# A change to a kernel

A Trainium2 kernel in raw Bass. Each change is traced through the code before it is run; then its result is given, and at the end why.

## The inputs

From the reference program:

~~~python
D_MODEL = 1024
BATCH = 1
SEQ = 256
DEPTH = 2
HEAD_DIM = 64
N_HEADS_A = 4
N_HEADS_B = 4
N_HEADS_C = 4
N_HEADS_D = 4
WA = N_HEADS_A * HEAD_DIM
WB = N_HEADS_B * HEAD_DIM
WC = N_HEADS_C * HEAD_DIM
WD = N_HEADS_D * HEAD_DIM
MIX_WIDTH = WA + WB + WC + WD
DIFF_HALF = HEAD_DIM // 2
Q_BLOCK = 128
MOBA_BLOCK = 256
MOBA_TOPK = 3
DSA_Q_RANK = 128
DSA_KV_RANK = 128
IDX_HEADS = 4
IDX_DIM = 64
DSA_TOPK_MAX = 256
T5_BUCKETS = 32
T5_MAX_DIST = 128
N_BIAS_HEADS = N_HEADS_A + N_HEADS_B + N_HEADS_D
D_FF = 2816
CONV_WIDTH = 3
EPS = 1e-6
NEG = -1e30
SPLIT_SIZES = (WA, WA, WA,
               WB, WB, WB,
               WC, WC, WC, N_HEADS_C, WC,
               DSA_Q_RANK, DSA_KV_RANK, IDX_DIM, IDX_HEADS)
IN_COLS = sum(SPLIT_SIZES)
kernel_name = "hybrid_parallel_heads_diff_moba_fox_dsa_convffn"
_drawn_inputs = setup_inputs
def setup_inputs(seed: int = 0) -> dict:
    key = jax.random.key(seed)
    ks = jax.random.split(key, 20)
    f32 = jnp.float32
    def nrm(k, shape, scale):
        return jax.random.normal(k, shape, f32) * scale
    return {
        "x": nrm(ks[0], (BATCH, SEQ, D_MODEL), 1.0),
        "c": nrm(ks[1], (BATCH, D_MODEL), 1.0),
        "w_ada": nrm(ks[2], (DEPTH, D_MODEL, 6 * D_MODEL), D_MODEL ** -0.5),
        "b_ada": nrm(ks[3], (DEPTH, 6 * D_MODEL), 0.02),
        "norm1_gain": 1.0 + nrm(ks[4], (DEPTH, D_MODEL), 0.02),
        "w_in": nrm(ks[5], (DEPTH, D_MODEL, IN_COLS), D_MODEL ** -0.5),
        "f_bias": 2.0 + nrm(ks[6], (DEPTH, N_HEADS_C), 0.5),
        "diff_lambda": nrm(ks[7], (DEPTH, 4, DIFF_HALF), 0.1),
        "diff_subln_gain": 1.0 + nrm(ks[8], (DEPTH, HEAD_DIM), 0.02),
        "w_dq_up": nrm(ks[9], (DEPTH, DSA_Q_RANK, WD), DSA_Q_RANK ** -0.5),
        "w_didx_q": nrm(ks[10], (DEPTH, DSA_Q_RANK, IDX_HEADS * IDX_DIM), DSA_Q_RANK ** -0.5),
        "w_dkv_up": nrm(ks[11], (DEPTH, DSA_KV_RANK, 2 * WD), DSA_KV_RANK ** -0.5),
        "w_out": nrm(ks[12], (DEPTH, MIX_WIDTH, D_MODEL), MIX_WIDTH ** -0.5),
        "t5_table": nrm(ks[13], (T5_BUCKETS, N_BIAS_HEADS), 0.5),
        "norm2_gain": 1.0 + nrm(ks[14], (DEPTH, D_MODEL), 0.02),
        "w_ffn_up": nrm(ks[15], (DEPTH, D_MODEL, 2 * D_FF), D_MODEL ** -0.5),
        "ffn_conv_w": nrm(ks[16], (DEPTH, CONV_WIDTH, 2 * D_FF), CONV_WIDTH ** -0.5),
        "ffn_conv_b": nrm(ks[17], (DEPTH, 2 * D_FF), 0.02),
        "w_ffn_down": nrm(ks[18], (DEPTH, D_FF, D_MODEL), D_FF ** -0.5),
        "final_gain": 1.0 + nrm(ks[19], (D_MODEL,), 0.02),
    }
def setup_inputs(seed=0):
    import zlib
    import numpy as np
    out = dict(_drawn_inputs(seed))
    spreads = {}
    factors = {'norm1_gain': 4.199,
     'diff_lambda': 3.941,
     'diff_subln_gain': 7.942,
     'norm2_gain': 2.919,
     'ffn_conv_b': 3.515,
     'final_gain': 2.887}
    for name, (base, spread) in spreads.items():
        noise = np.random.default_rng([zlib.crc32(name.encode()), seed]).standard_normal(out[name].shape)
        drawn = base * np.exp(spread * noise) if base else spread * noise
        out[name] = __import__('jax').numpy.asarray(drawn.astype(out[name].dtype))
    for name, factor in factors.items():
        out[name] = (out[name] * factor).astype(out[name].dtype)
    return out
~~~

## The kernel

This version passes the check below. Parts that the changes do not touch are left out, as marked.

~~~python
import math
from contextlib import ExitStack
import concourse.bass as bass
import numpy as np
from concourse import mybir
F32 = mybir.dt.float32
F32R = mybir.dt.float32r
ACT = mybir.ActivationFunctionType
ALU = mybir.AluOpType
AX = mybir.AxisListType
P = 128
EPS = 1e-6
BIG = 1e30
TAKEN = -3e38
D_MODEL, SEQ, DEPTH, D_FF = 1024, 256, 2, 2816
HEAD, HALF, HEADS = 64, 32, 4
GROUP = HEADS * HEAD
KT = D_MODEL // P
TT = SEQ // P
UC = 256
FT = D_FF // P
STEPS = FT // 2
BUCKETS, T5_MAX = 32, 128
TOPK = min(256, SEQ // 4)
REPEAT = 32
C_FC = 9 * GROUP
IN_COLS = C_FC + HEADS + GROUP + 2 * P + HEAD + HEADS
TAIL = IN_COLS - C_FC
T_GC, T_LAT = HEADS, HEADS + GROUP
T_KIDX = T_LAT + 2 * P
T_WIDX = T_KIDX + HEAD
IN_UNITS = [("tail", 512, TAIL - 512), ("tail", 256, 256), ("tail", 0, 256)]
NARROW = TAIL - 512
IN_UNITS += [(what, g, UC) for g in range(3) for what in "qkv"]
NI = len(IN_UNITS)
NO = D_MODEL // UC
PER_LAYER = NI + NO + 3 * STEPS
RAW = 3
MAPS = [(0, h, c) for h in range(4) for c in range(2)] + [(g, h, 0) for g in (1, 2, 3) for h in range(4)]
NM = len(MAPS)
SCALE = [HALF ** -0.5, HEAD ** -0.5, HEAD ** -0.5, HEAD ** -0.5]
V_BADA, V_N1, V_N2, V_CB = 0, 48, 56, 64
V_W0, V_W1 = 128, 128 + 2 * FT
V_W2, V_FIN = 256, 256 + 2 * FT
VROWS = [64 + 2 * FT, 4 * FT, 2 * FT + KT]
def bucket_rows():
    y = np.arange(384)
    dist = SEQ - 1 - y
    exact = BUCKETS // 2
    d = np.maximum(dist, 0)
    ratio = np.maximum(d, 1).astype(np.float32) / np.float32(exact)
    large = exact + (np.log(ratio) / np.float32(math.log(T5_MAX / exact)) * np.float32(BUCKETS - exact)).astype(np.int32)
    bucket = np.where(d < exact, d, np.minimum(large, BUCKETS - 1))
    rows = np.zeros((BUCKETS + 1, 384), np.float32)
    rows[bucket, y] = dist >= 0
    rows[BUCKETS] = dist < 0
    return rows
NA = 6 * D_MODEL // UC
SETUP_ADA = NA // 3
PAIR_FROM = [SETUP_ADA, NA // 2]
PAIR_TO = NA - 4
GAP_PAIRS = {1: [(0, PAIR_TO), (0, PAIR_TO + 2)], 2: [(1, SETUP_ADA), (1, SETUP_ADA + 2)],
             3: [(1, PAIR_TO), (1, PAIR_TO + 2)]}
GAP_BANKS = {1: (5, 6), 2: (3, 2), 3: (5, 6)}
GAP_BANK = {p: b for n in GAP_PAIRS for p, b in zip(GAP_PAIRS[n], GAP_BANKS[n])}
MLP_STEPS = [(1, 3, 5, 7), ()]
LAG = 2
def mlp_ada(l, j):
    if j not in MLP_STEPS[l]:
        return []
    first = 2 * MLP_STEPS[l].index(j)
    return [("ada", l + 1, u) for u in (first, first + 1)]
def gap_units(n):
    return [("ada", l, u + half) for l, u in GAP_PAIRS.get(n, []) for half in range(2)]
def direct_units():
    units = [("ada", 0, u) for u in range(SETUP_ADA)]
    for l in range(DEPTH):
        for e in layer_schedule(l):
            if e[0] == "latents":
                units.append(("dsa", l, 0))
            elif e[0] == "pair":
                units += [("ada", e[1], e[2]), ("ada", e[1], e[2] + 1)]
        units += gap_units(2 * l + 1)
        for j in range(STEPS):
            units += mlp_ada(l, j)
        units += gap_units(2 * l + 2)
    return units
def layer_schedule(l):
    s = []
    pairs = [("pair", l, u) for u in range(PAIR_FROM[l], PAIR_TO, 2)]
    early, late = (pairs[:2], pairs[2:]) if l == 0 else ([], pairs)
    gap = GAP_PAIRS.get(2 * l, [])
    turning = []
# ... lines 94 to 96 left out
    def next_pair():
        turning.append(late.pop(0))
        s.append(turning[0])
    def turn_pair():
        if turning:
            s.append(("pair_turn",) + turning.pop()[1:])
    def values(ms):
        for m in ms:
            s.append(("values", m))
            if m % 4 == 3:
                s.append(("heads", m // 4))
            if m == 7:
                s.append(("subln", 0))
            if m == 9:
                s.append(("subln_end", 0))
    def maps(n):
        nonlocal scored, turned
        for m in scored:
            s.append(("probs", m))
        values(turned)
        turned = scored
        scored = list(range(at[0], min(at[0] + n, NM)))
        at[0] += len(scored)
        if scored:
            s.append(("scores", scored[0]))
        for m in scored:
            s.append(("softmax", m))
# ... lines 124 to 126 left out
    s += early[0:1]
    s += [("split_hi", 3), ("latents_norm", 0), ("split_lo", 3), ("unit", 2, 0, 4)]
    s += [("pair_turn",) + e[1:] for e in early[0:1]] + [("pair_turn",) + p for p in gap[0:1]]
    s += early[1:2]
    s += [("unit", 2, 4, KT), ("evac", 2), ("latents", 0)]
    s += [("pair_turn",) + e[1:] for e in early[1:2]] + [("pair_turn",) + p for p in gap[1:2]]
    s += [("split_hi", 4), ("split_lo", 4)]
    s += [("split_hi", 5), ("split_lo", 5), ("forget", 0)]
    for i in range(3, NI):
        s.append(("unit", i, 0, KT // 2))
# ... lines 137 to 144 left out
        if i == 5:
            s += [("index", 2), ("index", 3)]
        s.append(("split_hi", i + RAW))
        if i >= 5:
            maps(2)
        if i != NI - 1:
            s.append(("split_lo", i + RAW))
        if i >= 5:
            s += choose[:2 if i in (6, 7) else 1]
            choose = choose[2 if i in (6, 7) else 1:]
    s.append(("turn", 0))
    maps(2)
    s.append(("split_lo", NI + 2))
    s.append(("unit", NI, 0, 2))
    turn_pair()
# ... lines 160 to 168 left out
    assert not late and not turning
    for i in range(NI, NI + NO):
        s.append(("unit", i, 6 if i < NI + 3 else 0, KT))
        if i + RAW < NI + NO + 2:
            s.append(("split_hi", i + RAW))
        s.append(("resid", i - NI))
        if i + RAW < NI + NO + 2:
            s.append(("split_lo", i + RAW))
    s.append(("mean", NO - 1))
    return s
def trunk(nc, x, c, w_ada, b_ada, norm1_gain, w_in, f_bias, diff_lambda, diff_subln_gain, w_dq_up,
          w_didx_q, w_dkv_up, w_out, t5_table, norm2_gain, w_ffn_up, ffn_conv_w, ffn_conv_b,
          w_ffn_down, final_gain, buckets, out):
    DIRECT = direct_units()
    DSLOTS = 4
# ... lines 184 to 186 left out
    with ExitStack() as ctx:
        def sb(name, shape, dt=F32):
            return ctx.enter_context(nc.sbuf_tensor(name, shape, dt))
        def sem(name):
            return ctx.enter_context(nc.semaphore(name))
        bank = [ctx.enter_context(nc.psum_tensor(f"bank{i}", [P, 512], F32)) for i in range(8)]
# ... lines 193 to 241 left out
        toeplitz = nc.dram_tensor("toeplitz", (3 * HEADS, REPEAT, 384), F32, kind="Internal").ap()
# ... lines 243 to 286 left out
        unit_used = sem("unit_used")
# ... lines 288 to 355 left out
        def unit_no(l, i):
            return PER_LAYER * l + i
        def vector_rows(l, t):
            return 2 * FT if (l, t) == (1, 2) else VROWS[t]
        def wait_raw(eng, n):
            eng.wait_ge(raw_in[n % RAW], 16 * (n // RAW + 1))
        def wait_used(eng, a):
            if DIRECT[a][1:] in sum_no and DIRECT[a][0] == "ada":
                eng.wait_ge(ada_summed, sum_no[DIRECT[a][1:]] + 1)
            else:
                eng.wait_ge(direct_used, product_no[DIRECT[a]] + 1)
        def direct_value(a):
            return 16 * sum(3 if DIRECT[b][0] == "dsa" else 1 for b in range(a % DSLOTS, a + 1, DSLOTS))
        def unit_bank(i):
            return bank[i % 2 if i < NI else i - NI]
        def pair_bank(l, u):
            if l == 0 and u < SETUP_ADA:
                return bank[(6, 1)[u // 2 % 2]]
            return bank[GAP_BANK.get((l, u), 7)]
        def ada_no(l, u):
            return NA * l + u
        def unit_width(i):
            return IN_UNITS[i][2] if i < NI else UC
        def down_part(ct):
            return bank[2][:, 0:SEQ] if ct == KT - 1 else bank[3 + ct // 2][:, (ct % 2) * SEQ:(ct % 2 + 1) * SEQ]
        def out_part_of(ct):
            return bank[4][:, 0:SEQ] if ct == KT - 1 else bank[ct // 2][:, (ct % 2) * SEQ:(ct % 2 + 1) * SEQ]
        def early_tiles(n):
            return 3 if n and n % 2 == 0 else 4
        def adds_before(n):
            return sum(early_tiles(m) - 1 for m in range(n))
        def unit_shape(i):
            return KT * unit_width(i)
# ... lines 389 to 408 left out
        SC = HEADS + NM
# ... lines 410 to 415 left out
        NT = len(turn_order)
# ... lines 417 to 427 left out
        def wait_turned(eng, l, n, slack=0):
            kind, k = freed_by[n]
            if kind == "act":
                eng.wait_ge(pt_act, act_frees * l + k)
            elif kind == "dve":
                eng.wait_ge(pt_dve, dve_frees * l + k)
            else:
                eng.wait_ge(turn_lo, 4 * l + k + 1)
        block = ctx.enter_context(nc.Block())
        @block.sync
        def _(sp):
            def rows(t, first, src, n):
                sp.dma_start(rows_in[first:first + n, :, t, :], src.rearrange("l (r n) -> r l n", n=P)).then_inc(
                    rows_sem[min(t, 1)], 16)
            def load_direct(a):
# ... lines 443 to 468 left out
            def load_mlp(l, o, what, j):
                n = unit_no(l, NI + NO + o)
                sp.wait_ge(lo_done, n - RAW + 1)
                dst = raw[n % RAW]
                if what == "down":
                    src = w_ffn_down[l, j * UC:(j + 1) * UC, :].rearrange("(f p) n -> p f n", p=P)
                    dst = dst[:, :].rearrange("p (f n) -> p f n", f=2)
                else:
                    c0 = j * UC + (D_FF if what == "value" else 0)
                    src = w_ffn_up[l].rearrange("(k p) n -> p k n", p=P)[:, :, c0:c0 + UC]
                    dst = dst[:, :].rearrange("p (k n) -> p k n", k=KT)
                sp.dma_start(dst, src).then_inc(raw_in[n % RAW], 16)
            def load_bias():
                sp.wait_ge(toep_out, 16)
                for q in range(0, P, REPEAT):
                    sp.dma_start(bias[q:q + REPEAT, :, :],
                                 bass.AP(tensor=toeplitz.tensor, offset=P - 1 - q,
                                         ap=[[384 - 1, REPEAT], [384 * REPEAT, 3 * HEADS], [1, SEQ]])).then_inc(
                        bias_in, 16)
# ... lines 488 to 584 left out
            def inverse_root(n):
                pool.wait_ge(ms_inv, n + 1)
                nc.gpsimd.tensor_tensor(root[:, :], root[:, :], minus_half[:, :], ALU.pow).then_inc(rooted, 1)
            def sum_squares(n):
                for k in range(1, early_tiles(n)):
                    pool.wait_ge(squares, KT * n + k + 1)
                    if k > 1:
                        pool.wait_ge(pair_summed, adds_before(n) + k - 1)
                    nc.gpsimd.tensor_tensor(wide[:, 0, :], wide[:, 0, :], wide[:, k, :], ALU.add).then_inc(
                        pair_summed, 1)
# ... lines 595 to 642 left out
        def _(pe):
            def product3(dst, lhs, rhs, first, last, check=False):
                (lh, ll), (rh, rl) = lhs, rhs
                pe.matmul(dst, lh, rh, start=first, stop=False, skip_group_check=check)
                pe.matmul(dst, lh, rl, start=False, stop=False, skip_group_check=check)
                return pe.matmul(dst, ll, rh, start=False, stop=last, skip_group_check=check)
            def ada_half(l, u, half, free):
                if free:
                    pe.wait_ge(mod_ready, free)
                a = direct_at[("ada", l, u + half)]
                pe.wait_ge(direct_in[a % DSLOTS], direct_value(a))
                w = direct[a % DSLOTS][:, :].rearrange("p (k n) -> p k n", k=KT)
                for i in range(2):
                    for g in range(4):
                        k = 4 * i + g
                        mm = pe.matmul(pair_bank(l, u)[32 * g:32 * g + 32, half * UC:(half + 1) * UC], cond[:, k, :],
                                       w[:, k, :], start=(i == 0), stop=(i == 1))
                mm.then_inc(direct_used, 1)
            def ada(l, u):
                free = max(u - 2, 0) if l == 0 and u < SETUP_ADA else ada_no(l, u)
                for half in range(2):
                    ada_half(l, u, half, free)
            def ada_turn(l, u):
                pe.wait_ge(ada_rows, pair_no[(l, u)] + 1)
                for ct in range(4):
                    mm = pe.transpose(pair_bank(l, u)[:, ct * P:(ct + 1) * P], ada_row[:, ct * P:(ct + 1) * P], ident[:, :])
                mm.then_inc(ada_turned, 2)
            def ada_columns(l, u, n):
                pe.wait_ge(mod_ready, ada_no(l, u))
                pe.wait_ge(ada_summed, sum_no[(l, u)] + n)
                for ct in range(2 * n):
                    c0 = (u % 2) * UC + ct * P
                    mm = pe.matmul(bank[7][:, ct:ct + 1], ada_row[:, c0:c0 + P], ones[:, 0:1], start=True, stop=True)
                mm.then_inc(ada_turned, n)
                turned[0] = ada_no(l, u + n)
            turned = [SETUP_ADA]
            def mean_part(n, tiles):
                for k in tiles:
                    if k == 0:
                        pe.wait_ge(pair_summed, adds_before(n + 1))
                    else:
                        pe.wait_ge(squares, KT * n + k + 1)
                    for t in range(TT):
                        mm = pe.matmul(bank[7][:, t:t + 1], wide[:, k, t * P:(t + 1) * P], mean_w[:, :],
                                       start=(k == early_tiles(n) and t == 0), stop=(k == KT - 1),
                                       skip_group_check=True)
                return mm
            def mean_early(n):
                if n:
                    pe.wait_ge(mod_ready, turned[0])
                mean_part(n, list(range(early_tiles(n), KT - 2)) + [0])
            def mean_late(n):
                mean_part(n, (KT - 2, KT - 1)).then_inc(ms_ready, 1)
            def mean_of(n):
                mean_early(n)
                mean_late(n)
            def spread(n):
                pe.wait_ge(rooted, n + 1)
                for t in range(TT):
                    mm = pe.matmul(rstd[:, t * P:(t + 1) * P], root[:, t:t + 1].to_broadcast([P, P]), ident[:, :],
                                   start=True, stop=True, skip_group_check=True)
                mm.then_inc(rstd_ready, 1)
            def mean_square(n):
                (first, second) = GAP_PAIRS[n]
                free = ada_no(*first)
                mean_early(n)
                ada_half(*first, 0, free)
                mean_late(n)
                ada_half(*first, 1, free)
                spread(n)
                ada_half(*second, 0, free)
                ada_half(*second, 1, free)
            def unit_product(l, i, bk, wait_act=None, k0=0, k1=KT):
                n = unit_no(l, i)
                pe.wait_ge(lo_done, n + 1)
                width = unit_width(i) if i < NI else UC
                wh = w_hi[n % RAW][:, 0:KT * width].rearrange("p (k n) -> p k n", k=KT)
                wl = w_lo[n % RAW][:, 0:KT * width].rearrange("p (k n) -> p k n", k=KT)
                if width < P:
                    for k in range(k0, k1):
                        if wait_act is not None:
                            pe.wait_ge(act_lo_ready, wait_act + k + 1)
                        mm = product3(bk[0:width, 0:SEQ], (wh[:, k, :], wl[:, k, :]), (act_hi[:, k, :], act_lo[:, k, :]),
                                      k == 0, k == KT - 1)
                    return mm
                token_rows = i < NI and IN_UNITS[i][0] in ("tail", "v")
                for k in range(k0, k1):
                    for t in range(2):
                        if wait_act is not None and t == 0:
                            pe.wait_ge(act_lo_ready, wait_act + k + 1)
                        s = slice(t * P, (t + 1) * P)
                        if token_rows:
                            mm = product3(bk[:, t * width:(t + 1) * width],
                                          (act_hi[:, k, s], act_lo[:, k, s]), (wh[:, k, :], wl[:, k, :]),
                                          k == 0 and t == 0, k == KT - 1, True)
                        else:
                            mm = product3(bk[:, t * SEQ:(t + 1) * SEQ], (wh[:, k, s], wl[:, k, s]),
                                          (act_hi[:, k, :], act_lo[:, k, :]), k == 0 and t == 0, k == KT - 1, True)
                return mm
            def last_out_unit(l):
                n = unit_no(l, NI + NO - 1)
                pe.wait_ge(lo_done, n + 1)
                wh = w_hi[n % RAW][:, :].rearrange("p (k n) -> p k n", k=KT)
                wl = w_lo[n % RAW][:, :].rearrange("p (k n) -> p k n", k=KT)
                for b, c in ((3, 0), (4, 1)):
                    s = slice(c * P, (c + 1) * P)
                    for k in range(KT):
                        mm = product3(bank[b][:, 0:SEQ], (wh[:, k, s], wl[:, k, s]), (act_hi[:, k, :], act_lo[:, k, :]),
                                      k == 0, k == KT - 1)
                    mm.then_inc(unit_used if c else first_half, 1)
            def turn_rows(b, c0, l, t):
                n = vector_rows(l, t)
                return pe.transpose(bank[b][:, c0:c0 + n], rows_in[0:n, l, t, :], ident[0:n, 0:n])
# ... lines 756 to 791 left out
            pe.wait_ge(vec_in, 5)
            def scores(l, first):
                for part in range(2):
                    for m in (first, first + 1):
                        g, h, comp = MAPS[m]
                        if part == 0 and m < 2:
# ... lines 798 to 808 left out
            for l in range(DEPTH):
                norm = 2 * l
                if l > 0:
                    mean_square(norm)
                for e in schedules[l]:
                    st, i = e[0], e[1]
                    if st == "unit":
# ... lines 816 to 819 left out
                        if i >= NI:
                            pe.wait_ge(turn_lo, 4 * l + e[3] // 2)
                        if i == NI + NO - 1:
                            last_out_unit(l)
                            continue
                        mm = unit_product(l, i, unit_bank(i), KT * norm if i < 2 else None, e[2], e[3])
                        if e[3] == KT:
                            mm.then_inc(unit_used, 1)
                    elif st == "mean":
                        mean_square(norm + 1)
                    elif st == "pair":
                        ada(e[1], e[2])
# ... lines 832 to 901 left out
                        pe.wait_ge(exp_ready, 2 * (NM * l + i) + 2)
                        for b in range(3):
                            mm = pe.transpose(bank[4 + n % 2][:, b * P:(b + 1) * P], soft[i % 3][:, b, :], ident[:, :])
                        mm.then_inc(t_ready, 1)
                    elif st == "values":
                        g, h, comp = MAPS[i]
                        slot, quad = i % 4, i // 4
                        wait_turned(pe, l, turn_no[("probs", i)])
                        if slot == 0 and quad > 0:
                            pe.wait_ge(o_read, 5 * l + quad)
                        pt = probT[i % 3]
                        o = bank[6][:, :].rearrange("p (t s d) -> p t s d", t=TT, s=4)
                        v = v_sb[:, g, :, h * HEAD:(h + 1) * HEAD]
                        pe.matmul(o[:, 0, slot, :], pt[:, 0, :], v[:, 0, :], start=True, stop=True)
                        pe.matmul(o[:, 1, slot, :], pt[:, 1, :], v[:, 0, :], start=True, stop=False)
                        pe.matmul(o[:, 1, slot, :], pt[:, 2, :], v[:, 1, :], start=False, stop=True).then_inc(
                            pv_ready, 1)
                    elif st == "turn":
                        n = turn_no[("turn", i, 0)]
                        wait_turned(pe, l, n - 2)
                        pe.wait_ge(group_ready, 4 * l + i + 1)
                        for w in range(2):
                            for t in range(TT):
                                mm = pe.transpose(bank[4 + n % 2][:, w * SEQ + t * P:w * SEQ + (t + 1) * P],
                                                  heads_out[:, i, t, w * P:(w + 1) * P], ident[:, :])
                        mm.then_inc(t_ready, 1)
                def up_first():
                    for k in range(KT):
                        for which in range(2):
                            mm = unit_product(l, NI + NO + which, bank[which], None if which else KT * (norm + 1),
                                              k, k + 1)
                            if k == KT - 1:
                                mm.then_inc(unit_used, 1)
                def up(j, which):
                    pe.wait_ge(conv_read, 2 * (STEPS * l + j - 1) + which + 1)
                    unit_product(l, NI + NO + 3 * j - 1 + which, bank[which]).then_inc(unit_used, 1)
                def down_product(j):
                    o = 3 * j + 4 if j < STEPS - 1 else 3 * STEPS - 1
                    n = unit_no(l, NI + NO + o)
                    pe.wait_ge(lo_done, n + 1)
                    pe.wait_ge(mlp_lo_ready, STEPS * l + j + 1)
                    wh = w_hi[n % RAW][:, :].rearrange("p (f n) -> p f n", f=2)
                    wl = w_lo[n % RAW][:, :].rearrange("p (f n) -> p f n", f=2)
                    for ct in range(KT):
                        for f in range(2):
                            s = slice(ct * P, (ct + 1) * P)
                            mm = product3(down_part(ct), (wh[:, f, s], wl[:, f, s]), (mlp_hi[:, f, :], mlp_lo[:, f, :]),
                                          j == 0 and f == 0 and ct in (0, 2, 4, 6, 7), j == STEPS - 1 and f == 1, True)
                        if j == STEPS - 1 and ct in (1, 3, 5, 6):
                            mm.then_inc(down_ready, 1)
                    mm.then_inc(unit_used, 1)
                up_first()
                pairs = GAP_PAIRS[norm + 1]
                ada_turn(*pairs[0])
                for j in range(1, STEPS):
                    up(j, 0)
                    if j == 1:
                        ada_turn(*pairs[1])
                        turned[0] = ada_no(*pairs[1]) + 2
                    up(j, 1)
                    if j == 1:
                        pe.wait_ge(mod_ready, turned[0])
                    down_product(j - 1)
                    for e in mlp_ada(l, j - LAG)[:1]:
                        ada_columns(e[1], e[2], 2)
                down_product(STEPS - 1)
            for q in range(2):
                if q:
# ... lines 970 to 977 left out
        def _(act):
            def split_hi(n, width=UC):
                wait_raw(act, n)
                if n >= RAW:
                    act.wait_ge(unit_used, n - RAW + 1)
                nc.scalar.activation(w_hi[n % RAW][:, 0:KT * width], raw[n % RAW][:, 0:KT * width],
                                     ACT.Copy).then_inc(hi_done, 1)
            def square(n, k):
                act.wait_ge(x_new, KT * n + k + 1)
                nc.scalar.activation(wide[:, k, :], xT[:, k, :], ACT.Square).then_inc(squares, 1)
            def squares_of(n):
                for k in range(KT):
                    square(n, k)
            def take_rows(l, u):
                wait_used(act, direct_at[("ada", l, u)])
                wait_used(act, direct_at[("ada", l, u + 1)])
                act.wait_ge(ada_turned, ada_no(l, u))
                nc.scalar.activation(ada_row[:, :], pair_bank(l, u)[:, :], ACT.Copy).then_inc(ada_rows, 1)
            def ada_scale(l, u):
                a = direct_at[("ada", l, u)]
                w = direct[a % DSLOTS]
                act.wait_ge(direct_in[a % DSLOTS], direct_value(a))
                for k in range(KT):
                    ins = nc.scalar.activation(w[:, k * UC:(k + 1) * UC], w[:, k * UC:(k + 1) * UC], ACT.Identity,
                                               scale=cond[:, k, 0:1])
                ins.then_inc(ada_scaled, 1)
            def modulated(n, l, shift):
                for k in range(KT):
                    act.wait_ge(scaled, KT * n + k + 1)
                    nc.scalar.activation(act_hi[:, k, :], wide[:, k, :], ACT.Identity,
                                         bias=mod[:, l, shift + k:shift + k + 1]).then_inc(act_hi_ready, 1)
# ... lines 1009 to 1027 left out
            for i in range(2):
                split_hi(i, unit_width(i))
            take_rows(0, 6)
            for l in range(DEPTH):
                if l > 0:
                    squares_of(2 * l)
                modulated(2 * l, l, 0)
                split_hi(unit_no(l, 2), unit_width(2))
                for e in schedules[l]:
                    st, i = e[0], e[1]
                    if st == "split_hi":
                        split_hi(unit_no(l, i), unit_width(i))
                    elif st == "narrow":
                        act.wait_ge(narrow_turned, l + 1)
# ... lines 1042 to 1045 left out
                    elif st == "evac":
                        kind, g, width = IN_UNITS[i]
                        act.wait_ge(unit_used, unit_no(l, i) + 1)
                        src = bank[i % 2][:, 0:2 * width].rearrange("p (t n) -> p t n", t=2)
                        if width < P:
# ... lines 1051 to 1121 left out
                    elif st == "turn":
                        n = turn_no[("turn", i, 0)]
                        act.wait_ge(t_ready, NT * l + n + 1)
                        act.wait_ge(unit_used, unit_no(l, NI))
                        nc.scalar.activation(act_hi[:, 2 * i:2 * i + 2, :],
                                             bank[4 + n % 2][:, :].rearrange("p (w t) -> p w t", w=2),
                                             ACT.Copy).then_inc(turn_hi, 1)
                    elif st == "resid":
                        square(2 * l + 1, 2 * i)
                        square(2 * l + 1, 2 * i + 1)
                first = unit_no(l, NI + NO)
                modulated(2 * l + 1, l, 3 * KT)
                take_rows(*GAP_PAIRS[2 * l + 1][0])
                def last_tap(j, which):
                    o = which if j == 0 else 3 * j - 1 + which
                    act.wait_ge(unit_used, first + o + 1)
                    if j > 0:
                        act.wait_ge(prod_done, STEPS * l + j)
                    for f in range(2):
                        ch = which * FT + 2 * j + f
                        nc.scalar.activation(conv[:, which, f, :], bank[which][:, f * SEQ:(f + 1) * SEQ], ACT.Identity,
                                             scale=vec[:, l, V_W2 + ch:V_W2 + ch + 1],
                                             bias=vec[:, l, V_CB + ch:V_CB + ch + 1]).then_inc(tap_ready, 1)
                for j in range(STEPS):
                    if j < STEPS - 1:
                        split_hi(first + 3 * j + 2)
                    last_tap(j, 0)
                    if j == 0:
                        take_rows(*GAP_PAIRS[2 * l + 1][1])
                    if j < STEPS - 1:
                        split_hi(first + 3 * j + 3)
                    last_tap(j, 1)
                    act.wait_ge(conv_read, 2 * (STEPS * l + j) + 1)
                    nc.scalar.activation(silu, conv[:, 0, :, :], ACT.Silu).then_inc(silu_ready, 1)
                    split_hi(first + (3 * j + 4 if j < STEPS - 1 else 3 * STEPS - 1))
                    act.wait_ge(prod_done, STEPS * l + j + 1)
                    if j > 0:
                        act.wait_ge(unit_used, first + 3 * j + 2)
                    nc.scalar.activation(mlp_hi[:, :, :], prod, ACT.Copy).then_inc(mlp_hi_ready, 1)
                    for e in mlp_ada(l, j):
                        if e[1:] in scaled_no:
                            ada_scale(e[1], e[2])
                if l + 1 < DEPTH:
                    for i in range(2):
                        split_hi(unit_no(l + 1, i), unit_width(i))
            squares_of(2 * DEPTH)
            act.wait_ge(rooted, 2 * DEPTH + 1)
            for q in range(2):
                act.wait_ge(finT_ready, 2 * q + 2)
                nc.scalar.activation(x_tok[:, 1, 512 * q:512 * q + 512], bank[2 * q + 1][:, :], ACT.Identity,
                                     scale=root[:, 1:2]).then_inc(out_part[1], 1)
        @block.vector
        def _(dve):
            count = [0]
            def own(ins):
                count[0] += 1
                ins.then_inc(dve_own, 1)
                dve.wait_ge(dve_own, count[0])
            def split_lo(n, width=UC):
                dve.wait_ge(hi_done, n + 1)
                s = slice(0, KT * width)
                nc.vector.tensor_tensor(w_lo[n % RAW][:, s], raw[n % RAW][:, s], w_hi[n % RAW][:, s].bitcast(F32),
                                        ALU.subtract).then_inc(lo_done, 1)
            def take_mean(n):
                dve.wait_ge(ms_ready, n + 1)
                nc.vector.tensor_scalar(root[:, :], bank[7][:, 0:TT], EPS, None, ALU.add).then_inc(ms_inv, 1)
            def modulated(n, l, which):
                dve.wait_ge(rstd_ready, n + 1)
                shift = 3 * KT * which
                def low_half(k):
                    dve.wait_ge(act_hi_ready, KT * n + k + 1)
                    nc.vector.scalar_tensor_tensor(act_lo[:, k, :], wide[:, k, :], mod[:, l, shift + k:shift + k + 1],
                                                   act_hi[:, k, :].bitcast(F32), ALU.add, ALU.subtract).then_inc(
                        act_lo_ready, 1)
                for k in range(KT):
                    nc.vector.scalar_tensor_tensor(wide[:, k, :], xT[:, k, :], amp[:, which, k:k + 1], rstd,
                                                   ALU.mult, ALU.mult).then_inc(scaled, 1)
                    if k >= 1:
                        low_half(k - 1)
                low_half(KT - 1)
            def residual(l, gate, kt, src):
                nc.vector.scalar_tensor_tensor(xT[:, kt, :], src, mod[:, l, gate * KT + kt:gate * KT + kt + 1],
                                               xT[:, kt, :], ALU.mult, ALU.add).then_inc(x_new, 1)
            def take_mod(l, u):
                n = ada_no(l, u + 2)
                dve.wait_ge(ada_turned, n)
                s = slice(2 * u, 2 * u + 4)
                nc.vector.tensor_reduce(mod[:, l, s], pair_bank(l, u)[:, :].rearrange("p (c g r) -> p c g r", g=4, r=32)[:, :, :, 0],
                                        AX.X, ALU.add).then_inc(mod_ready, 2)
                dve.wait_ge(mod_ready, n)
                nc.vector.tensor_tensor(mod[:, l, s], mod[:, l, s], vec[:, l, V_BADA + 2 * u:V_BADA + 2 * u + 4],
                                        ALU.add).then_inc(mod_done, 1)
            def take_columns(l, u, n):
                dve.wait_ge(ada_turned, ada_no(l, u + n))
                nc.vector.tensor_tensor(mod[:, l, 2 * u:2 * (u + n)], bank[7][:, 0:2 * n],
                                        vec[:, l, V_BADA + 2 * u:V_BADA + 2 * (u + n)], ALU.add).then_inc(mod_ready, n)
            def wait_mod(n):
                dve.wait_ge(mod_ready, n)
                dve.wait_ge(mod_done, sum(ada_no(*p) < n for p in pair_no))
            def amplitudes(l, which):
                v = V_N2 if which else V_N1
                own(nc.vector.scalar_tensor_tensor(amp[:, which, :], mod[:, l, KT * (3 * which + 1):KT * (3 * which + 2)],
                                                   1.0, vec[:, l, v:v + KT], ALU.add, ALU.mult))
            nc.vector.memset(tab[BUCKETS:BUCKETS + 1, :], -BIG).then_inc(tab_ready, 1)
# ... lines 1226 to 1235 left out
            for l in range(DEPTH):
                nc.vector.tensor_scalar(gain64[:, l, :], gain64[:, l, :], 1.0 - lam_init[l], None, ALU.mult)
            take_mod(0, 2)
            take_mean(0)
            dve.wait_ge(lam_exp, 1)
            for l in range(DEPTH):
                own(nc.vector.tensor_tensor(nlam[:, l:l + 1], lam_ex[:, 2 * l + 1:2 * l + 2], lam_ex[:, 2 * l:2 * l + 1],
                                            ALU.subtract))
                own(nc.vector.tensor_scalar(nlam[:, l:l + 1], nlam[:, l:l + 1], -lam_init[l], None, ALU.add))
            for i in range(2):
                split_lo(i, unit_width(i))
            take_mod(0, 4)
            take_mod(0, 6)
            wait_mod(SETUP_ADA)
            amplitudes(0, 0)
            for l in range(DEPTH):
# ... lines 1252 to 1254 left out
                modulated(2 * l, l, 0)
                split_lo(unit_no(l, 2), unit_width(2))
                for e in schedules[l]:
                    st, i = e[0], e[1]
                    if st == "split_lo":
                        split_lo(unit_no(l, i), unit_width(i))
                    elif st == "pair_turn":
                        take_mod(e[1], e[2])
                    elif st == "latents_norm":
# ... lines 1264 to 1277 left out
                        for t in range(TT):
                            for w in range(2):
                                last = nc.vector.tensor_scalar(latn[:, t, w, :], tail[:, t, T_LAT + w * P:T_LAT + (w + 1) * P],
                                                               lat_ss[:, 2 * t + w:2 * t + w + 1], None, ALU.mult)
                        last.then_inc(lat_ready, 1)
                    elif st == "forget":
# ... lines 1284 to 1286 left out
                        nc.vector.scalar_tensor_tensor(fz[:, 1, :], fz[:, 0, :], -1.0, fz[:, 0, :], ALU.mult, ALU.max).then_inc(fz_ready, 1)
                        nc.vector.tensor_scalar(fz[:, 2, :], fz[:, 0, :], 0.0, None, ALU.min).then_inc(fz_ready, 1)
                        dve.wait_ge(fe_ready, 2 * l + 2)
                        nc.vector.tensor_tensor(fz[:, 3, :], fz[:, 2, :], fz[:, 1, :], ALU.subtract).then_inc(lf_ready, 1)
                        dve.wait_ge(gate_exp, l + 1)
                        own(nc.vector.tensor_scalar(gate_c, gate_c, 0.5, 0.5, ALU.mult, ALU.add))
                    elif st == "index":
                        for h in (i,):
# ... lines 1295 to 1297 left out
                            for t, b in ((0, slice(0, 1)), (1, slice(1, 3))):
                                w = tail[:, t, T_WIDX + h:T_WIDX + h + 1]
                                if h == 0:
                                    nc.vector.tensor_scalar(score[:, b, :], relu[0][:, b, :], w, None,
                                                            ALU.mult).then_inc(idx_acc, 1)
                                else:
# ... lines 1304 to 1387 left out
                    elif st == "resid":
                        if i == 0:
                            wait_mod(NA * l + PAIR_TO)
                            amplitudes(l, 1)
                        if i == NO - 1:
                            dve.wait_ge(first_half, l + 1)
                            residual(l, 2, 2 * i, out_part_of(2 * i))
                        dve.wait_ge(unit_used, unit_no(l, NI + i) + 1)
                        if i < NO - 1:
                            residual(l, 2, 2 * i, out_part_of(2 * i))
                        residual(l, 2, 2 * i + 1, out_part_of(2 * i + 1))
                first = unit_no(l, NI + NO)
                take_mean(2 * l + 1)
                modulated(2 * l + 1, l, 1)
                def taps(j, which):
                    dve.wait_ge(tap_ready, 4 * (STEPS * l + j) + 2 * which + 2)
                    for tap, lag in ((V_W1, 1), (V_W0, 2)):
                        for f in range(2):
                            ch = which * FT + 2 * j + f
                            dst = conv[:, which, f, lag:SEQ]
                            ins = nc.vector.scalar_tensor_tensor(
                                dst, bank[which][:, f * SEQ:(f + 1) * SEQ - lag], vec[:, l, tap + ch:tap + ch + 1], dst,
                                ALU.mult, ALU.add)
                            if lag == 1:
                                ins.then_inc(dve_own, 1)
                                count[0] += 1
                        if lag == 1:
                            dve.wait_ge(dve_own, count[0])
                    ins.then_inc(conv_read, 1)
                for j in range(STEPS):
                    if j < STEPS - 1:
                        split_lo(first + 3 * j + 2)
                    taps(j, 0)
                    if j < 2:
                        take_mod(*GAP_PAIRS[2 * l + 1][j])
                    for e in mlp_ada(l, j - LAG - 1)[:1]:
                        take_columns(e[1], e[2], 2)
                    if j < STEPS - 1:
                        split_lo(first + 3 * j + 3)
                    taps(j, 1)
                    dve.wait_ge(silu_ready, STEPS * l + j + 1)
                    dve.wait_ge(conv_read, 2 * (STEPS * l + j) + 2)
                    nc.vector.tensor_tensor(prod, silu, conv[:, 1, :, :], ALU.mult).then_inc(prod_done, 1)
                    split_lo(first + (3 * j + 4 if j < STEPS - 1 else 3 * STEPS - 1))
                    dve.wait_ge(mlp_hi_ready, STEPS * l + j + 1)
                    nc.vector.tensor_tensor(mlp_lo[:, :, :], prod, mlp_hi[:, :, :].bitcast(F32),
                                            ALU.subtract).then_inc(mlp_lo_ready, 1)
                wait_mod(NA * (l + 1) + (SETUP_ADA if l + 1 < DEPTH else 0))
                if l + 1 < DEPTH:
                    split_lo(unit_no(l + 1, 0), unit_width(0))
                for k in range(KT):
                    if k < KT - 1:
                        dve.wait_ge(down_ready, 4 * l + (1, 1, 2, 2, 3, 3, 4)[k])
                    else:
                        dve.wait_ge(unit_used, unit_no(l + 1, 0))
                    residual(l, 5, k, down_part(k))
                    if l + 1 == DEPTH:
                        dve.wait_ge(x_new, KT * 2 * DEPTH + k + 1)
                        nc.vector.tensor_scalar(final[:, k, :], xT[:, k, :], vec[:, 0, V_FIN + k:V_FIN + k + 1], None,
                                                ALU.mult).then_inc(fin_ready, 1)
                if l + 1 < DEPTH:
                    split_lo(unit_no(l + 1, 1), unit_width(1))
            take_mean(2 * DEPTH)
            dve.wait_ge(rooted, 2 * DEPTH + 1)
            for q in range(2):
                dve.wait_ge(finT_ready, 2 * q + 1)
                nc.vector.tensor_scalar(x_tok[:, 0, 512 * q:512 * q + 512], bank[2 * q][:, :], root[:, 0:1], None,
                                        ALU.mult).then_inc(out_part[0], 1)
def kernel(**inputs):
    import concourse.bacc as bacc
    from concourse.bass_utils import run_bass_kernel_spmd
    names = ["x", "c", "w_ada", "b_ada", "norm1_gain", "w_in", "f_bias", "diff_lambda", "diff_subln_gain",
             "w_dq_up", "w_didx_q", "w_dkv_up", "w_out", "t5_table", "norm2_gain", "w_ffn_up", "ffn_conv_w",
             "ffn_conv_b", "w_ffn_down", "final_gain"]
    nc = bacc.Bacc("TRN2", target_bir_lowering=False, num_devices=1, dynamic_dma_scratch_size=4096)
    arrays = {f"in_{n}": np.ascontiguousarray(inputs[n]) for n in names}
    arrays["in_buckets"] = bucket_rows()
    args = [nc.dram_tensor(n, a.shape, mybir.dt.from_np(a.dtype), kind="ExternalInput").ap() for n, a in arrays.items()]
    args.append(nc.dram_tensor("out_0", (1, SEQ, D_MODEL), F32, kind="ExternalOutput").ap())
# ... lines 1467 to 1470 left out
~~~

## The check

Each version is built for the chip and then run in the instruction-level simulator with its race detector on. The run must end, and the outputs must be finite and agree with the reference within bounds. A version can fail by a data race, a semaphore race, a deadlock, NaN or inf, wrong values, a read of memory that it has not written, or a refusal by the build. The simulator fills memory that was never written with NaN and refuses most reads of bytes that still belong to an earlier tile.

## Change 1, to the kernel above

~~~diff
--- before.py
+++ after.py
@@ -63,7 +63,7 @@
              3: [(1, PAIR_TO), (1, PAIR_TO + 2)]}
 GAP_BANKS = {1: (5, 6), 2: (3, 2), 3: (5, 6)}
 GAP_BANK = {p: b for n in GAP_PAIRS for p, b in zip(GAP_PAIRS[n], GAP_BANKS[n])}
-MLP_STEPS = [(1, 3, 5, 7), ()]
+MLP_STEPS = [(2, 4, 6, 8), ()]
 LAG = 2
 def mlp_ada(l, j):
     if j not in MLP_STEPS[l]:
@@ -926,12 +926,11 @@
                                                   heads_out[:, i, t, w * P:(w + 1) * P], ident[:, :])
                         mm.then_inc(t_ready, 1)
                 def up_first():
-                    for k in range(KT):
-                        for which in range(2):
-                            mm = unit_product(l, NI + NO + which, bank[which], None if which else KT * (norm + 1),
-                                              k, k + 1)
-                            if k == KT - 1:
-                                mm.then_inc(unit_used, 1)
+                    for which, k0, k1 in [(which, k, k + 1) for k in range(KT // 2) for which in range(2)] + [
+                            (0, KT // 2, KT), (1, KT // 2, KT)]:
+                        mm = unit_product(l, NI + NO + which, bank[which], None if which else KT * (norm + 1), k0, k1)
+                        if k1 == KT:
+                            mm.then_inc(unit_used, 1)
                 def up(j, which):
                     pe.wait_ge(conv_read, 2 * (STEPS * l + j - 1) + which + 1)
                     unit_product(l, NI + NO + 3 * j - 1 + which, bank[which]).then_inc(unit_used, 1)
@@ -1148,12 +1147,12 @@
                     last_tap(j, 0)
                     if j == 0:
                         take_rows(*GAP_PAIRS[2 * l + 1][1])
-                    if j < STEPS - 1:
-                        split_hi(first + 3 * j + 3)
+                    split_hi(first + (3 * j + 3 if j < STEPS - 1 else 3 * STEPS - 1))
                     last_tap(j, 1)
                     act.wait_ge(conv_read, 2 * (STEPS * l + j) + 1)
                     nc.scalar.activation(silu, conv[:, 0, :, :], ACT.Silu).then_inc(silu_ready, 1)
-                    split_hi(first + (3 * j + 4 if j < STEPS - 1 else 3 * STEPS - 1))
+                    if j < STEPS - 1:
+                        split_hi(first + 3 * j + 4)
                     act.wait_ge(prod_done, STEPS * l + j + 1)
                     if j > 0:
                         act.wait_ge(unit_used, first + 3 * j + 2)
@@ -1422,16 +1421,18 @@
                         take_mod(*GAP_PAIRS[2 * l + 1][j])
                     for e in mlp_ada(l, j - LAG - 1)[:1]:
                         take_columns(e[1], e[2], 2)
-                    if j < STEPS - 1:
-                        split_lo(first + 3 * j + 3)
+                    split_lo(first + (3 * j + 3 if j < STEPS - 1 else 3 * STEPS - 1))
                     taps(j, 1)
                     dve.wait_ge(silu_ready, STEPS * l + j + 1)
                     dve.wait_ge(conv_read, 2 * (STEPS * l + j) + 2)
                     nc.vector.tensor_tensor(prod, silu, conv[:, 1, :, :], ALU.mult).then_inc(prod_done, 1)
-                    split_lo(first + (3 * j + 4 if j < STEPS - 1 else 3 * STEPS - 1))
+                    if j < STEPS - 1:
+                        split_lo(first + 3 * j + 4)
                     dve.wait_ge(mlp_hi_ready, STEPS * l + j + 1)
                     nc.vector.tensor_tensor(mlp_lo[:, :, :], prod, mlp_hi[:, :, :].bitcast(F32),
                                             ALU.subtract).then_inc(mlp_lo_ready, 1)
+                for e in mlp_ada(l, STEPS - 1 - LAG)[:1]:
+                    take_columns(e[1], e[2], 2)
                 wait_mod(NA * (l + 1) + (SETUP_ADA if l + 1 < DEPTH else 0))
                 if l + 1 < DEPTH:
                     split_lo(unit_no(l + 1, 0), unit_width(0))
~~~

### Trace

1. The diff, hunk by hunk.
- `MLP_STEPS`: layer 0 steps (1,3,5,7) become (2,4,6,8). It moves `mlp_ada`, hence `ada_scale`, `ada_columns`, `take_columns`; touches `direct` slots, `ada_row`, bank 7, `ada_scaled`, `ada_summed`, `ada_turned`, `mod_ready`.
- `up_first`: k 0..3 alternate between units 0 and 1, then unit 0 takes k 4..7, then unit 1 does; banks 0 and 1, `act_lo_ready`, `unit_used`.
- ACT loop: at j=10 the split of offset 32 moves before `last_tap(10, 1)`; `w_hi`, `raw_in`, `hi_done`.
- DVE loop: at j=10 `split_lo` of offset 32 moves before `taps(10, 1)`; `w_lo`, `lo_done`.
- DVE after the loop: `take_columns` for `mlp_ada(l, STEPS - 1 - LAG)`; bank 7, `mod`, `mod_ready`.

2. Constants: KT=8, STEPS=11, NI=12, NO=4, PER_LAYER=49, NA=24, SETUP_ADA=8. The first MLP unit of layer 0 is 16.

3. Does the new tuple reorder `DIRECT`? `direct_units` walks j upward and `first = 2 * MLP_STEPS[l].index(j)` gives 0,2,4,6 as before. The eight units (1,0)..(1,7) stand between `gap_units(1)` and `gap_units(2)` in the same order, so slot `a % DSLOTS` and `direct_value(a)` are unchanged.

4. Does every pair keep a consumer? PE calls `mlp_ada(l, j - LAG)` for j=1..10: steps 2,4,6,8 are met at j=4,6,8,10. DVE calls `mlp_ada(l, j - LAG - 1)`: steps 2,4,6 are met at j=5,7,9, and step 8 would need j=11, outside `range(STEPS)`. The added loop evaluates `mlp_ada(0, 8)`, giving `take_columns(1, 6, 2)`. No other step in the old or new tuple is missed, and for layer 1 the list is empty.

5. `mod_ready` and `ada_turned` by hand. The gap pairs (0,20),(0,22) leave both at 24. PE j=4: `ada_columns(1,0,2)` waits `mod_ready` 24, raises `ada_turned` to 26. DVE j=5 waits 26, raises `mod_ready` to 26. PE j=6 waits 26 and gives 28; DVE j=7 follows. PE j=8 waits 28, gives 30; DVE j=9 follows. PE j=10 waits 30, gives 32; the added call waits 32 and raises `mod_ready` to 32. The next line, `wait_mod(NA * (l + 1) + SETUP_ADA)`, wants exactly 32, so the added call must precede it, and it does.

6. Can PE j=10 and the tail call wait on each other? PE reaches `ada_columns(1,6,2)` after `down_product(9)`, needing `mod_ready` 30, from DVE j=9, and `ada_summed`, which follows ACT's scaling at the end of j=8. The DVE tail call needs the PE columns, which are queued before `down_product(10)`. Nothing PE needs for those columns comes from DVE after its loop. The cycle does not form.

7. Bank 7 after the late read. The next PE writer is `mean_early(2)`, guarded by `pe.wait_ge(mod_ready, turned[0])`. `turned[0]` is set to 24 at j=1, then by `ada_columns` to 26, 28, 30, 32. At 32 the tail read has completed, because its increment is attached to the reading instruction. Within the loop each rewrite waits the preceding take in the same way. The Trainium skill's PSUM page asks for semaphores by bank and quadrant; this does it by bank.

8. `ada_row`. ACT's `take_rows(0,22)` at j=0 and PE's `ada_turn` at j=1 precede the first column product in both tuples. The next ACT write, for pair (1,8), waits `ada_turned >= 32`, the increment of the last `ada_columns`, so its reads are over. ada_sum, with the summing engine's own waits, is partly left out.

9. Direct loads. `ada_scale` for those of (1,6),(1,7) in `scaled_no` now runs at the end of ACT j=8, waiting for `direct_in`. Their slots last held (1,2),(1,3), scaled at j=4; the reload is guarded by those being summed. In turn (1,10),(1,11) reuse the slots of (1,6),(1,7), and `wait_used` tests `ada_summed`. `load_direct` and its place in the SP queue are left out; the printed dependencies run only backward in step order.

10. `up_first` by hand: (0,0,1),(1,0,1),...,(0,3,4),(1,3,4),(0,4,8),(1,4,8). Each (unit, k) appears once. `start` is `k == 0 and t == 0`, once per bank: `first_mm` in bank 0 cannot clear bank 1's bits, as the Trainium skill's PSUM page puts the zero region within one bank. `stop` falls at k=7, t=1's last matmul.
   Are the activations of unit 1 ready although it passes `wait_act` None? For k<4 unit 0 with the same k waits `act_lo_ready >= 8*(norm+1)+k+1` just before on PE. For k 4..7 unit 0 has waited for all four already. `act_lo` follows `act_hi` through `low_half`'s wait, so both are covered.
   `k1 == KT` is true only in the last two calls, unit 0 then unit 1: `unit_used` goes to first+1, then first+2, the numbers `last_tap(0, which)` waits for.

11. The moved `split_hi(first + 32)`. Its wait is `unit_used >= first + 30`. PE finishes offsets in the order 29 (`up(10,0)`), 30, 31 (`down(9)`), 32. Value first+30 means offset 29 is done, the last user of slot (first+32)%3. `last_tap(10,0)` just before waits first+30 as well, so the `unit_used` wait brings no new stall.
   Data: `load_mlp` for offset 32 waits `lo_done` of offset 29, made by DVE at the start of j=9's successor range: j=8 would split 26,27,28.
   
12. Correction to step 11: DVE j=9 splits 3*9+2=29, then 30, then 31, so `lo_done` for 29 comes early in j=9. ACT j=10 is later than anything this requires. Offset 32 still follows 31 on both ACT and DVE, so `hi_done` and `lo_done` keep counting in unit order.

13. DVE `split_lo(first + 32)` waits `hi_done`, issued by ACT before `last_tap(10,1)`. `taps(10,1)` needs that later tap. ACT's split waits for no DVE work of j=10, so DVE blocks only on an instruction ahead of ACT's next dependency. Writing `w_lo` is safe because `hi_done` itself followed completion of offset 29. For j=0..9 the offsets 3j+3 and 3j+4 stand where they stood.

14. End of layer 0: `split_hi(unit_no(1,0))` = unit first+33 waits first+31, offset 30, issued before PE's column wait. DVE's `split_lo` follows the tail take; no count shifts. The final layer's residual waits are untouched.

15. Operands: the tail call is a VectorE add of a PSUM input and an SBUF input into SBUF, the same legal form as in the loop. `mod[:, 1, 12:16]` is written before `wait_mod(32)` and before amplitudes and `modulated(2, ...)`.

16. Weighing. No printed line yields a fault. The riskiest new access is the tail read of bank 7, closed by PE's `mod_ready` wait on `turned[0]` = 32; the omitted SP and pool lines carry the remaining doubt. The forecast is that the version passes.

Verdict before the run: it passes the check (chance of passing: 90 in 100).

### Result

The version passed the check. It also gave the right result on a Trainium2 chip.

## Why change 1 passed

A near version deadlocked:

~~~text
DeadlockException: Deadlock detected!
simulate(): machine quiescent with 18 timeline(s) still parked — deadlock:
  core 0 I-248: parked on SemWait { wait: SyncWait { sync_type: semaphore, id: 130, ant_name: Some("lo_done"), wait_mode: sem_ge_imm, wait_value: Some(50), wait_reg: None }, receive_overhead_ns: 0 }
  core 0 I-3809: parked on SemWait { wait: SyncWait { sync_type: semaphore, id: 137, ant_name: Some("mod_ready"), wait_mode: sem_ge_imm, wait_value: Some(32), wait_reg: None }, receive_overhead_ns: 12 }
[cut]
~~~

From that version to this one:

~~~diff
--- before.py
+++ after.py
@@ -1432,4 +1432,6 @@
                     nc.vector.tensor_tensor(mlp_lo[:, :, :], prod, mlp_hi[:, :, :].bitcast(F32),
                                             ALU.subtract).then_inc(mlp_lo_ready, 1)
+                for e in mlp_ada(l, STEPS - 1 - LAG)[:1]:
+                    take_columns(e[1], e[2], 2)
                 wait_mod(NA * (l + 1) + (SETUP_ADA if l + 1 < DEPTH else 0))
                 if l + 1 < DEPTH:
~~~

The delicate place is the handover of modulation columns from PE to VectorE. PE takes `mlp_ada(l, j - LAG)`, so steps 2, 4, 6, 8 are served at j = 4, 6, 8, 10. VectorE takes `mlp_ada(l, j - LAG - 1)`, so it serves 2, 4, 6 at j = 5, 7, 9, and step 8 would need j = 11, outside `range(STEPS)`. The added `for e in mlp_ada(l, STEPS - 1 - LAG)[:1]: take_columns(e[1], e[2], 2)` takes pair (1, 6) and raises `mod_ready` from 30 to 32. It stands before `wait_mod(NA * (l + 1) + ...)`, which asks for 32.

The near version lacks only those lines. By the code `mod_ready` stays at 30, and the message shows a wait parked at `mod_ready` 32. That is likely VectorE's `wait_mod` or PE's `mean_early(2)`, since both want 32. `split_lo(unit_no(l + 1, 0), ...)` would make `lo_done` 50 and comes after `wait_mod`. So the wait at 50 starves too; it is likely a raw load for unit 52.

The deciding rule comes from the code, with the message agreeing: every produced pair needs its take before the first wait for the total. In the old tuple step 7 was taken at j = 10, inside the loop.

The trace in hindsight. The forecast was right, and step 4 decided it, with step 5 supplying the total 32.

Step 10 is false in "`stop` falls at k=7, t=1's last matmul": `k == KT - 1` is passed for both t, so stop is set at k = 7 for t = 0 and t = 1. Step 11's "start of j=9's successor range" is also false: offset 29 is split at the start of j = 9, as step 12 put right.

Steps 8 and 9 rested partly on left-out lines (ada_sum, load_direct). The passing run settles for the simulator that those waits do not deadlock or race here, and the stated chip run gave the right result.

To carry over. When steps of a software pipeline move later in a loop, evaluate each engine's lagged index at the last trip, and check that any consumer pushed past the loop is drained before the first wait on the full semaphore count.
